# A change to a kernel

A Trainium2 kernel in raw Bass. Each change is traced through the code before it is run; then its result is given, and at the end why.

## The inputs

From the reference program:

~~~python
D_MODEL = 1024
BATCH = 1
SEQ = 256
DEPTH = 2
HEAD_DIM = 64
D_ATTN = D_MODEL // 2
ATTN_HEADS = D_ATTN // HEAD_DIM
Q_BLOCK = 128
D_CONV = D_MODEL // 4
CONV_K = 3
D_POOL = D_MODEL // 4
POOL_WINDOWS = (2, 4, 8, 16)
POOL_GROUPS = len(POOL_WINDOWS)
POOL_GROUP_DIM = D_POOL // POOL_GROUPS
POOL_OUT_DIM = D_MODEL // POOL_GROUPS
N_BRANCHES = 3
D_FF = -(-8 * D_MODEL // (3 * 256)) * 256
EPS = 1e-6
IN_SIZES = (D_ATTN, D_ATTN, D_ATTN, ATTN_HEADS, D_CONV, D_CONV, D_CONV, D_POOL, N_BRANCHES * D_MODEL)
D_IN = sum(IN_SIZES)
IN_SPLITS = tuple(int(v) for v in np.cumsum(IN_SIZES)[:-1])
N_MIXERS = 2
N_MLA_LAYERS = (DEPTH + 1) // 2
N_DIL_LAYERS = DEPTH // 2
MLA_HEADS = 16
MLA_NOPE = 64
MLA_ROPE = 32
MLA_QK = MLA_NOPE + MLA_ROPE
MLA_V = 64
Q_LORA = 3 * D_MODEL // 8
KV_LORA = D_MODEL // 4
MLA_IN = Q_LORA + KV_LORA + MLA_ROPE
ROPE_THETA = 10000.0
DIL_GROUPS = ((128, 1), (512, 4), (2048, 16))
N_DIL_GROUPS = len(DIL_GROUPS)
DIL_HEADS = 16
N_MOD = 6
def setup_inputs(seed=0):
    out = dict(first_inputs(seed))
    for name, value in second_inputs(seed + 1).items():
        if name != "x":
            out[name + "_2"] = value
    return out
def setup_inputs(seed=0):
    import zlib
    import numpy as np
    out = dict(_drawn_inputs(seed))
    spreads = {}
    factors = {'q_norm_g': 8.0,
     'k_norm_g': 8.0,
     'norm_ffn_g': 3.127,
     'norm_mix_2': 8.0,
     'norm_mlp_2': 2.954,
     'mla_g_qa_2': 8.0,
     'mla_w_qb_2': 3.361,
     'mla_g_kva_2': 8.0,
     'mla_g_q_2': 8.0,
     'mla_g_k_2': 8.0,
     'dil_g_q_2': 8.0,
     'dil_g_k_2': 8.0,
     'rel_bias_2': 8.0}
    for name, (base, spread) in spreads.items():
        noise = np.random.default_rng([zlib.crc32(name.encode()), seed]).standard_normal(out[name].shape)
        drawn = base * np.exp(spread * noise) if base else spread * noise
        out[name] = jnp.asarray(drawn.astype(out[name].dtype))
    for name, factor in factors.items():
        out[name] = (out[name] * factor).astype(out[name].dtype)
    return out
~~~

## The kernel

This version passes the check below. Parts that the changes do not touch are left out, as marked.

~~~python
from contextlib import ExitStack
import concourse.bass as bass
from concourse import mybir
F32 = mybir.dt.float32
F32R = mybir.dt.float32r
BF16 = mybir.dt.bfloat16
I32 = mybir.dt.int32
ALU = mybir.AluOpType
ACT = mybir.ActivationFunctionType
AX = mybir.AxisListType.X
P = 128
S = 256
TT = S // P
D = 1024
DK = D // P
DEPTH = 2
# ... lines 17 to 21 left out
NF1 = FF1 // 256
# ... lines 23 to 33 left out
PAD = 16
DIL = ((128, 1), (512, 4), (2048, 16))
NEG = -1e30
RAW = 3
# ... lines 38 to 44 stand in the diff
    edges = list(range(1, 9)) + _FAR
    steps = [(-1e9, 15)]
    for b in range(14, -1, -1):
        steps.append((float(-(edges[b] - 1)), b))
# ... lines 49 to 79 left out
def block_pair(nc, ins, out):
    A = ins
    with ExitStack() as ctx:
        def sem(name):
            return ctx.enter_context(nc.semaphore(name))
        def sb(name, shape, dt=F32, at=None):
            return (at or ctx).enter_context(nc.sbuf_tensor(name, shape, dt))
# ... lines 87 to 97 left out
        ones = sb("ones", [P, 1])
        mhalf = sb("mhalf", [P, 32])
        ss, ms, rstd = (sb(n, [P, 2, 32]) for n in ("ss", "ms", "rstd"))
        NA_ROWS, NB_ROWS = 105, 108
        colA, colB = sb("colA", [P, NA_ROWS]), sb("colB", [P, NB_ROWS])
        fb = sb("fb", [H1, DEPTH])
        csil = sb("csil", [P, DK])
        mods = sb("mods", [P, DEPTH, 48])
        gain2 = sb("gain2", [P, DEPTH, 2, DK])
# ... lines 107 to 114 left out
        def c_mix2(l): return 48 + 8 * l
        def c_mlp2(l): return 64 + 8 * l
        def c_conv(l, j): return 80 + 6 * l + 2 * j
        C_COND, C_QA, C_KVA = 92, 100, 103
        def b_ada(l): return 48 * l
# ... lines 120 to 147 left out
            mg = gates[:, 2 * DK:3 * DK, :]
            mt = [sb(f"mt{i}", [P, 2, S], at=ph) for i in range(2)]
        with ExitStack() as ph:
            sqf = sb("sqf", [P, D], at=ph)
# ... lines 152 to 158 stand in the diff
            hi16, lo16 = sb("hi16", [96, S], at=ph), sb("lo16", [96, S], at=ph)
            ihi, ilo = sb("ihi", [96, S], I32, ph), sb("ilo", [96, S], I32, ph)
            relk, relq = sb("relk", [96, S], at=ph), sb("relq", [96, S], at=ph)
            thr = sb("thr", [96, 1], at=ph)
# ... lines 163 to 189 left out
        with ExitStack() as ph:
# ... lines 191 to 197 left out
            gbc = sb("gbc", [P, D], at=ph)
            gy1 = [sb(f"gy1_{i}", [P, TT, 256], at=ph) for i in range(2)]
        with ExitStack() as ph:
            sqp = sb("sqp", [P, D], at=ph)
            xnp = sb("xnp", [P, TT, D], at=ph)
# ... lines 203 to 208 stand in the diff
        s_w, s_a, s_acc = sem("projection_summed"), sem("attention_summed"), sem("down_chunk_added")
        drained = [sem(f"bank_drained{i}") for i in range(WB + AB)]
        s_rows, s_const, s_set = sem("rows_loaded"), sem("constants_loaded"), sem("memsets_done")
        s_cols, s_ropein, s_rope = sem("columns_ready"), sem("angles_ready"), sem("rope_ready")
        s_x = sem("x_loaded")
        s_ss, s_ms, s_rstd, s_xn = sem("squares_summed"), sem("mean_square_ready"), sem("rstd_ready"), sem("x_normed")
        s_hhi, s_hlo = sem("h_high_ready"), sem("h_low_ready")
        s_sq = sem("head_squares_ready")
        s_z, s_zt, s_cum = sem("forget_logit_ready"), sem("forget_softplus_ready"), sem("forget_sum_ready")
        s_cv, s_cvhi, s_cvlo = sem("conv_ready"), sem("conv_high_ready"), sem("conv_low_ready")
        s_pd = sem("pool_ready")
        s_logit, s_nmax, s_exp, s_prob = (sem(n) for n in ("logits_ready", "row_max_ready", "exp_ready", "probs_ready"))
        s_athi, s_atlo = sem("attn_high_ready"), sem("attn_low_ready")
        s_hidhi, s_hidlo = sem("hidden_high_ready"), sem("hidden_low_ready")
        s_ada = [sem(f"ada_arrived{i}") for i in range(AR)]
        s_adaused, s_adasum, s_csil = sem("ada_piece_used"), sem("ada_summed"), sem("cond_ready")
        s_bin, s_bprep, s_step, s_g = sem("bias_inputs_loaded"), sem("bias_prep"), sem("bucket_steps_ready"), sem("steps_built")
        s_bout, s_bld = sem("bias_stored"), [sem(f"bias_loaded{i}") for i in range(2)]
        s_mods, s_latn, s_q96, s_sq96 = sem("mods_ready"), sem("latent_normed"), sem("heads_normed"), sem("head96_squares")
# ... lines 228 to 233 stand in the diff
        chunks, chunk_at, names = [], {}, []
        def chunk(name, src):
            chunk_at[name] = len(chunks)
            names.append(name)
            chunks.append(src)
        def kmajor(w, c0, n):
            return w[:, c0:c0 + n].rearrange("(k p) n -> p k n", p=P)
        for l in range(DEPTH):
            w_in = A["w_in"][l]
            chunk(("F", l), kmajor(w_in, F_AT, P))
            for n, c0 in (("Q", 0), ("K", DA), ("V", 2 * DA)):
# ... lines 245 to 297 left out
        def full(eng, name):
            s, n, b, _ = jobs[name]
            eng.wait_ge(s, n)
            return bank[b]
        def drain_sem(name):
            return drained[jobs[name][2]]
        def emptied(eng, name):
            _, _, b, k = jobs[name]
            eng.wait_ge(drained[b], k)
        block = ctx.enter_context(nc.Block())
        @block.tensor
        def _(pe):
            n = {"w": 0, "a": 0, "acc": 0, "c": 0}
            ended = {"w": 0, "a": 0}
            def begin(kind, name):
                j, nb = n[kind], (WB if kind == "w" else AB)
                n[kind] += 1
                b = j % nb + (WB if kind == "a" else 0)
                if j >= nb:
                    pe.wait_ge(drained[b], j // nb)
                jobs[name] = (kind, None, b, j // nb + 1)
                return bank[b]
            def end(ins, name):
                kind, _, b, k = jobs[name]
                s = s_w if kind == "w" else s_a
                ins.then_inc(s, 1)
                ended[kind] += 1
                jobs[name] = (s, ended[kind], b, k)
# ... lines 326 to 358 left out
            def norm(e, xn):
                pe.wait_ge(s_xn, 2 * e + 2)
# ... lines 361 to 381 left out
            def ffn_down(key, c, accs, nf, hid0):
# ... lines 383 to 385 left out
                for t in range(TT):
                    for half in range(2):
                        for k in range(2):
                            m = mm3(accs[2 * t + half][:, :], aT_hi[:, sl + k, P * t:P * t + P],
                                    aT_lo[:, sl + k, P * t:P * t + P], w[0][:, k, 512 * half:512 * half + 512],
                                    w[1][:, k, 512 * half:512 * half + 512], c == 0 and k == 0, c == nf - 1 and k == 1)
                n["acc"] += 1
                m.then_inc(s_acc, 1)
                chunk_done.append((s_acc, n["acc"]))
                if c == nf - 1:
# ... lines 396 to 401 stand in the diff
                w = weights(("F", l))
                bk = begin("w", ("F", l))
                for k in range(DK):
                    m = mm3(bk[:, 0:S], w[0][:, k, :], w[1][:, k, :], hT_hi[:, k, :], hT_lo[:, k, :], k == 0, k == DK - 1)
                end(m, ("F", l))
# ... lines 407 to 493 left out
                accs = None
                for c in range(NF1 + 1):
                    if c < NF1:
# ... lines 497 to 500 left out
                        for u in range(3 * c, min(3 * c + 3, NU)):
                            pe.wait_ge(s_g, NU * l + u + 1)
                            bk = begin("w", ("B", l, u))
# ... lines 504 to 506 left out
                            end(m, ("B", l, u))
                    if c:
                        if c == 1:
# ... lines 510 to 521 stand in the diff
                        kk = col0 + 4 * half + k
                        m = pe.matmul(bk[:, P * k:P * k + P], mods[:, i, kk:kk + 1].broadcast_to([P, P]), ident[:, :],
                                      start=True, stop=True)
                    end(m, ("gb", e, half))
# ... lines 526 to 532 left out
            def mlp(i):
# ... lines 534 to 536 left out
                accs = None
                for c in range(NF2 + 1):
# ... lines 539 to 542 left out
                    if c:
                        if c == 1:
                            accs = [begin("a", ("M2", i, "sum", q)) for q in range(4)]
# ... lines 546 to 575 left out
            for i in range(MH + 2):
# ... lines 577 to 583 left out
                if 1 <= i <= MH:
                    u = unitm(i - 1)
                    pe.wait_ge(s_prob, u + 1)
                    bk = begin("a", ("T", u))
# ... lines 588 to 591 left out
                    end(m, ("T", u))
                if i >= 2:
                    u = unitm(i - 2)
                    emptied(pe, ("T", u))
                    pt = PTm[u % 2]
                    head_out(u, ("O", u // 2), lambda kt, h=i - 2: Vm[:, kt, 64 * h:64 * h + 64],
# ... lines 598 to 603 stand in the diff
                todo = []
                for g in range(NG):
                    for m3 in range(3):
                        w = weights(("D", j, g, m3))
                        token_major(("D", j, g, m3), w, 0, 256, hT_hi, hT_lo, 0, DK)
                        used(("D", j, g, m3))
# ... lines 610 to 612 left out
                        if m3 < 2:
                            todo.append((8 + 6 * j + 2 * g + m3, ("D", j, g, m3)))
# ... lines 615 to 618 left out
                for i in range(HB + 1):
# ... lines 620 to 628 left out
                    if 1 <= i <= HB:
                        u = unitd(HB * j + i - 1)
                        pe.wait_ge(s_prob, u + 1)
                        for g in range(NG):
                            bk = begin("a", ("T", u, g))
                            for kt in range(TT):
                                for t in range(TT):
                                    c0 = S * g + P * kt
# ... lines 637 to 650 left out
        for l in range(DEPTH):
            row_loads += [(rowA[c_mix(l):c_mix(l) + 8, :], rows_of(A["norm_mix_g"][l])),
# ... lines 653 to 657 left out
                          (rowB[b_ada(l):b_ada(l) + 48, :], rows_of(A["ada_b_2"][l]))]
# ... lines 659 to 665 left out
                          (rowB[B_K1:B_K1 + 2, half:half + 64], A["k_norm_g"]),
                          (rowB[B_DQ:B_DQ + 3, half:half + 64], A["dil_g_q_2"][0]),
                          (rowB[B_DK:B_DK + 3, half:half + 64], A["dil_g_k_2"][0])]
        assert len(row_loads) == N_ROWS_DMA
# ... lines 670 to 681 stand in the diff
                if c >= RAW:
                    sp.wait_ge(s_lo, c - RAW + 1)
                sp.dma_start(view(raw[c % RAW], c), src).then_inc(s_raw[c % RAW], 16)
                if name[0] == "PX":
                    l = name[1]
                    if l:
                        sp.wait_ge(jobs[("YP", l - 1, 3)][0], jobs[("YP", l - 1, 3)][1])
                    sp.dma_start(poolw[:, :, :], A["pool_w"][l].rearrange("(a b) c d -> (b c) a d", b=2))\
                      .then_inc(s_poolw, 16)
                if name[0] == "DN":
# ... lines 692 to 699 stand in the diff
            sp.wait_ge(s_out, 16)
        @block.gpsimd
        def _(pool):
            steps = [0]
            def link(ins):
                steps[0] += 1
                ins.then_inc(s_pc, 1)
                pool.wait_ge(s_pc, steps[0])
            pool.memset(rowB[:, :], 0.0).then_inc(s_set0, 1)
            pool.memset(ones[:, :], 1.0).then_inc(s_set, 1)
            pool.memset(mhalf[:, :], -0.5).then_inc(s_set, 1)
            pool.wait_ge(s_set, 2)
            e = [0]
            def rsqrt(w):
                i = e[0]
# ... lines 715 to 720 stand in the diff
                    rsqrt(TT * 4)
                emptied(pool, ("PX", l))
                for b in (pu, s2, s4):
# ... lines 724 to 727 left out
                link(pool.tensor_tensor(s2[:, :, 1:n], pu[:, :, 1:n], pu[:, :, 0:n - 1], ALU.add))
                link(pool.tensor_tensor(s4[:, :, 2:n], s2[:, :, 2:n], s2[:, :, 0:n - 2], ALU.add))
                link(pool.tensor_tensor(s8[:, 4:n], s4[:, 1, 4:n], s4[:, 1, 0:n - 4], ALU.add))
                link(pool.tensor_tensor(s16[:, 8:n], s8[:, 8:n], s8[:, 0:n - 8], ALU.add))
                for dst, src, i, p0 in ((pd, s2[:, 0, :], 0, 0), (pd, s4[:, 0, :], 0, 64),
                                        (pd, s8[:, :], 1, 0), (pd, s16[:, :], 1, 64)):
# ... lines 734 to 764 stand in the diff
            rsqrt(TT)
        @block.scalar
        def _(act):
            steps, split_next = [0], [0]
            def link(ins):
                steps[0] += 1
                ins.then_inc(s_ac, 1)
                act.wait_ge(s_ac, steps[0])
            def split_ahead(name, ahead=2):
                while split_next[0] <= min(chunk_at[name] + ahead, len(chunks) - 1):
# ... lines 775 to 790 left out
            act.activation(colA[:, :], bank[jobs["colA"][2]][:, 0:NA_ROWS], ACT.Copy).then_inc(drain_sem("colA"), 1)
            full(act, "colB")
            act.activation(colB[:, :], bank[jobs["colB"][2]][:, 0:NB_ROWS], ACT.Copy).then_inc(drain_sem("colB"), 1)
            emptied(act, "colB")
            act.activation(csil[:, :], colA[:, C_COND:C_COND + 8], ACT.Silu).then_inc(s_csil, 1)
# ... lines 796 to 825 left out
            def exps(u, src, dst, segs, scale, wait_logits, drain=None):
# ... lines 827 to 830 left out
                for t, (a, b) in enumerate(segs):
                    ins = act.activation(dst(a, b), src(a, b), ACT.Exp, bias=nmax[:, u % 2, t:t + 1], scale=scale,
                                         accum_out=zsum[:, u % 2, t:t + 1])
                    ins.then_inc(s_exp, 1)
# ... lines 835 to 837 left out
            for l in range(DEPTH):
# ... lines 839 to 847 left out
                def qk_out(i):
# ... lines 849 to 852 left out
                    act.activation(dst[:, 2 * c:2 * c + 2, :], bk[:, :].rearrange("p (a s) -> p a s", a=2), ACT.Copy,
                                   scale=col).then_inc(drain_sem(("qkT", r)), 1)
# ... lines 855 to 859 left out
                for c in range(2):
                    split_ahead(("V", l, c))
                    bk = full(act, ("V", l, c))
                    act.activation(V1[:, :, 256 * c:256 * c + 256], bk[:, :].rearrange("p (t n) -> p t n", t=TT), ACT.Copy)\
                       .then_inc(drain_sem(("V", l, c)), 1)
                    if c == 0:
                        qk_out(3)
                for nm in ("PX", "CX", "CC", "CB"):
# ... lines 868 to 872 left out
                    act.activation(dst, bk[:, :].rearrange("p (a s) -> p a s", a=2), ACT.Copy)\
                       .then_inc(drain_sem((nm, l)), 1)
                g = 0
                def gate(c):
                    split_ahead(("G", l, c))
                    bk = full(act, ("G", l, c))
                    act.activation(gates[:, 2 * c:2 * c + 2, :], bk[:, :].rearrange("p (a s) -> p a s", a=2), ACT.Tanh,
                                   scale=0.5).then_inc(drain_sem(("G", l, c)), 1)
                for i in range(H1 + 2):
# ... lines 882 to 887 left out
                    if 1 <= i <= H1:
                        u = unit1(l, i - 1)
                        bk = full(act, ("T", u))
                        act.activation(PT1[u % 2][:, :], bk[:, 0:3 * P], ACT.Copy).then_inc(drain_sem(("T", u)), 1)
# ... lines 892 to 912 left out
                act.wait_ge(s_xn, 2 * (2 * l + 1) + 2)
# ... lines 914 to 925 left out
                for c in range(NF1 + 1):
                    if c < NF1:
# ... lines 928 to 931 left out
                        act.activation(sg[c % 2][:, :, :], bk[:, :].rearrange("p (a s) -> p a s", a=2), ACT.Silu)\
                           .then_inc(drain_sem(("GT", l, c)), 1)
# ... lines 934 to 944 left out
            def gate_rows(e, dst):
                for half in range(2):
                    bk = full(act, ("gb", e, half))
                    act.activation(dst[:, 512 * half:512 * half + 512], bk[:, :], ACT.Copy)\
                       .then_inc(drain_sem(("gb", e, half)), 1)
# ... lines 950 to 952 left out
            def mlp(i):
# ... lines 954 to 956 left out
                for c in range(NF2 + 1):
                    if c < NF2:
# ... lines 959 to 962 left out
                        act.activation(rl[c % 2][:, :, :], bk[:, :].rearrange("p (a s) -> p a s", a=2), ACT.Relu)\
                           .then_inc(drain_sem(("M1", i, c)), 1)
                        act.wait_ge(s_hid32, NF2 * i + c + 1)
                        if c >= 3:
                            act.wait_ge(*chunk_done[chunk_at[("M2", i, c - 3)]])
# ... lines 968 to 973 left out
            for c in range(3):
# ... lines 975 to 977 left out
                act.activation(lat[:, :, 256 * c:256 * c + w], bk[:, :].rearrange("p (t n) -> p t n", t=TT)[:, :, 0:w],
                               ACT.Copy).then_inc(drain_sem(("LI", c)), 1)
            emptied(act, ("LI", 0))
            emptied(act, ("LI", 1))
            for t in range(TT):
                for n, (a, b) in enumerate(((0, QL), (QL, QL + KVL))):
                    ins = act.activation(sq96[:, a:b], lat[:, t, a:b], ACT.Square,
                                         accum_out=ss[:, 0, 2 * t + n:2 * t + n + 1])
                    if (t, n) == (1, 1):
                        ins.then_inc(s_latss, 1)
# ... lines 988 to 990 left out
            for c in range(4):
                split_ahead(("QB", c))
                for t in range(TT):
                    bk = full(act, ("QB", c, t))
                    act.activation(q96[:, t, 384 * c:384 * c + 384], bk[:, 0:384], ACT.Copy)\
                       .then_inc(drain_sem(("QB", c, t)), 1)
# ... lines 997 to 1002 left out
            def turned96(what, dst, col):
                for hp in range(MH // 2):
                    bk = full(act, (what, hp))
                    act.activation(dst[:, 2 * hp:2 * hp + 2, :], bk[0:MQK, :].rearrange("p (a s) -> p a s", a=2),
                                   ACT.Copy, scale=col).then_inc(drain_sem((what, hp)), 1)
            squares96(0)
            turned96("qT", qTm, gq8[0:MQK, 5:6])
            for c in range(2):
                split_ahead(("KV", c), 2)
                for t in range(TT):
                    for half in range(2):
# ... lines 1014 to 1020 left out
                        act.activation(Vm[:, t, 64 * h0:64 * h0 + 256].rearrange("p (h n) -> p h n", h=4),
                                       v[:, :, MNOPE:P], ACT.Copy).then_inc(drain_sem(nm), 1)
            squares96(1)
            turned96("kT", kTm, colB[0:MQK, B_MK:B_MK + 1])
            for i in range(MH + 2):
# ... lines 1026 to 1035 left out
                if 1 <= i <= MH:
                    u = unitm(i - 1)
                    bk = full(act, ("T", u))
                    act.activation(PTm[u % 2][:, :, :], bk[:, :].rearrange("p (a s) -> p a s", a=2), ACT.Copy)\
                       .then_inc(drain_sem(("T", u)), 1)
# ... lines 1041 to 1053 left out
            for j in range(4):
                todo = []
                def qk_out(r, g, m3):
                    bk = full(act, ("qkT", r))
                    dst, col = (qTd, gq8[:, 2 + g:3 + g]) if m3 == 0 else (kTd, colB[:, B_DK + g:B_DK + g + 1])
                    act.activation(dst[:, g, :, :], bk[:, :].rearrange("p (a s) -> p a s", a=2), ACT.Copy,
                                   scale=col).then_inc(drain_sem(("qkT", r)), 1)
                for b in range(2):
                    bias_load(HB * j + b)
                for g in range(NG):
                    for m3 in range(3):
# ... lines 1065 to 1069 left out
                        else:
                            bk = full(act, nm)
                            act.activation(Vd[:, g, :, :], bk[:, :].rearrange("p (t n) -> p t n", t=TT), ACT.Copy)\
                               .then_inc(drain_sem(nm), 1)
# ... lines 1074 to 1077 left out
                for i in range(HB + 1):
# ... lines 1079 to 1085 left out
                    if 1 <= i <= HB:
                        u = unitd(HB * j + i - 1)
                        for g in range(NG):
                            bk = full(act, ("T", u, g))
                            act.activation(PTd[:, g, :, :], bk[:, :].rearrange("p (a s) -> p a s", a=2), ACT.Copy)\
                               .then_inc(drain_sem(("T", u, g)), 1)
# ... lines 1092 to 1100 left out
        def _(dve):
            steps, split_next, e = [0], [0], [0]
            def link(ins):
                steps[0] += 1
                ins.then_inc(s_dc, 1)
                dve.wait_ge(s_dc, steps[0])
# ... lines 1107 to 1113 left out
            def rms(src, width, n):
                i = e[0]
                e[0] += 1
                dve.tensor_scalar(ms[:, i % 2, 0:width], src, 1.0 / n, EPS, ALU.mult, ALU.add).then_inc(s_ms, 1)
                dve.wait_ge(s_rstd, i + 1)
                return rstd[:, i % 2, :]
            def norm(ev, xn):
                dve.wait_ge(s_ss, 2 * ev + 2)
                r = rms(ss[:, 0, 0:TT], TT, D)
                for t in range(TT):
                    dve.tensor_scalar(xn[:, t, :], x[:, t, :], r[:, t:t + 1], None, ALU.mult).then_inc(s_xn, 1)
            def bias_out(l, u):
# ... lines 1126 to 1130 left out
                dve.tensor_tensor(stage[:, :, k0:k0 + 8].rearrange("p (g h) k -> p g h k", g=NG),
                                  bk[:, 0:8 * NG * DH].rearrange("p (k g h) -> p g h k", k=8, g=NG),
                                  dmask[:, :, 8 * u:8 * u + 8].unsqueeze(2).broadcast_to([P, NG, DH, 8]), ALU.add)\
                   .then_inc(drain_sem(nm), 1)
# ... lines 1135 to 1143 left out
            def norm_out(names, gain, shift, tiles):
                for kp, nm in enumerate(names):
                    bk = full(dve, nm)
                    w = min(2, tiles - 2 * kp)
                    for i in range(w):
                        k = 2 * kp + i
                        b = bk[:, S * i:S * i + S]
                        if shift is None:
                            ins = dve.tensor_scalar(h32[kp % 2][:, i, :], b, gain(k), None, ALU.mult)
                        else:
                            ins = dve.tensor_scalar(h32[kp % 2][:, i, :], b, gain(k), shift(k), ALU.mult, ALU.add)
                        if i < w - 1:
                            link(ins)
                    ins.then_inc(drain_sem(nm), 1)
                    h_low(h32[kp % 2][:, 0:w, :], hT_lo[:, 2 * kp:2 * kp + w, :], hT_hi[:, 2 * kp:2 * kp + w, :])
            def head_norm(job, r, sqbuf, buf):
# ... lines 1160 to 1167 left out
                dve.tensor_tensor(buf[:, :, :].rearrange("p t (h n) -> p (t h) n", n=HD),
                                  bk[:, :].rearrange("p (a n) -> p a n", n=HD),
                                  rr[:, 0:8].unsqueeze(2).broadcast_to([P, 8, HD]), ALU.mult)\
                   .then_inc(drain_sem(job), 1)
            def probs(u, p, segs):
                dve.wait_ge(s_exp, 2 * u + 2)
                link(dve.reciprocal(rz[:, u % 2, :], zsum[:, u % 2, :]))
                for t, (a, b) in enumerate(segs):
                    ins = dve.tensor_scalar(p(t, a, b), p(t, a, b), rz[:, u % 2, t:t + 1], None, ALU.mult)
                    if t == 0:
                        link(ins)
                ins.then_inc(s_prob, 1)
            def at_low(pair, k):
                bk = full(dve, ("O", pair))
                dve.tensor_copy(h32[pair % 2][:, 0, :], bk[:, 0:S]).then_inc(drain_sem(("O", pair)), 1)
# ... lines 1183 to 1197 left out
            c1 = 6.28125
# ... lines 1199 to 1203 left out
            link(dve.scalar_tensor_tensor(out=ang[:, 2, :], in0=ang[:, 1, :], scalar=-c1, in1=ang[:, 0, :], op0=ALU.mult, op1=ALU.add))
            link(dve.scalar_tensor_tensor(out=ang[:, 0, :], in0=ang[:, 1, :], scalar=-c2, in1=ang[:, 2, :], op0=ALU.mult, op1=ALU.add))
            link(dve.scalar_tensor_tensor(out=ang[:, 2, :], in0=ang[:, 1, :], scalar=-c3, in1=ang[:, 0, :], op0=ALU.mult, op1=ALU.add))
            def wrap(dst, src):
                link(dve.tensor_scalar(ang[:, 5, :], src, two_pi / 2, -two_pi, ALU.is_gt, ALU.mult))
                link(dve.tensor_tensor(ang[:, 5, :], ang[:, 5, :], src, ALU.add))
                link(dve.tensor_scalar(dst, ang[:, 5, :], -two_pi / 2, two_pi, ALU.is_lt, ALU.mult))
                link(dve.tensor_tensor(dst, dst, ang[:, 5, :], ALU.add))
                link(dve.tensor_scalar(dst, dst, 3.1415925, -3.1415925, ALU.min, ALU.max))
            wrap(ang[:, 3, :], ang[:, 2, :])
            link(dve.tensor_scalar(ang[:, 0, :], ang[:, 2, :], two_pi / 4, None, ALU.add))
# ... lines 1215 to 1220 stand in the diff
                norm_out([("nrm", 2 * l, kp) for kp in range(4)], lambda k: colA[:, c_mix(l) + k:c_mix(l) + k + 1], None, DK)
                split_ahead(("F", l))
                bk = full(dve, ("F", l))
                dve.tensor_scalar(zf[:, :], bk[0:H1, 0:S], fb[:, l:l + 1], None, ALU.add).then_inc(drain_sem(("F", l)), 1)
# ... lines 1225 to 1229 left out
                dve.tensor_tensor_scan(ncum[:, :], mf[:, :], zero8[:, :], 0.0, ALU.add, ALU.add).then_inc(s_cum, 1)
# ... lines 1231 to 1241 left out
                dve.tensor_tensor(zc[:, :, 2:], bk[:, :].rearrange("p (a s) -> p a s", a=2), cxs[:, :, :], ALU.mult)\
                   .then_inc(drain_sem(("CC", l)), 1)
# ... lines 1244 to 1257 left out
                for i in range(H1 + 2):
                    if i < H1:
# ... lines 1260 to 1263 left out
                        for t, (a, b) in enumerate(segs):
                            ins = dve.tensor_tensor_reduce(L1[u % 2][:, a:b], bk[:, a:b], causal[:, a:b], 1.0, NEG,
# ... lines 1266 to 1268 left out
                        ins.then_inc(drain_sem(("S", u)), 1)
# ... lines 1270 to 1292 left out
                for gi in range(4):
                    bk = full(dve, ("YP", l, gi))
                    for i in range(2):
                        k = 2 * gi + i
                        ins = dve.tensor_scalar(mt[gi % 2][:, i, :], bk[:, S * i:S * i + S],
# ... lines 1298 to 1300 left out
                    ins.then_inc(drain_sem(("YP", l, gi)), 1)
# ... lines 1302 to 1305 left out
                for br, what in ((1, "YC"), (0, "YA")):
                    for jp in range(4):
# ... lines 1308 to 1312 left out
                        dve.scalar_tensor_tensor(out=mt[jp % 2][:, :, :], in0=gt, scalar=1.0,
                                                 in1=bk[:, :].rearrange("p (a s) -> p a s", a=2), op0=ALU.add,
                                                 op1=ALU.mult).then_inc(drain_sem(nm), 1)
                        emptied(dve, nm)
                        m2 = mg[:, 2 * jp:2 * jp + 2, :]
                        ins = dve.tensor_tensor(m2, m2, mt[jp % 2][:, :, :], ALU.add)
                        if br:
                            link(ins)
                        else:
                            ins.then_inc(s_mg, 1)
                            h_low(m2, hT_lo[:, 2 * jp:2 * jp + 2, :], hT_hi[:, 2 * jp:2 * jp + 2, :], 0.5)
                for c in range(4):
# ... lines 1325 to 1328 left out
                    dve.tensor_tensor(xs, xs, bk[:, :].rearrange("p (t n) -> p t n", t=TT), ALU.add).then_inc(drain_sem(nm), 1)
# ... lines 1330 to 1341 left out
                dve.tensor_copy(dres[:, 0, :], bk[0:96, 0:NG * DH]).then_inc(drain_sem(("steps", l)), 1)
# ... lines 1343 to 1348 left out
                for c in range(NF1 + 1):
                    if c < NF1:
# ... lines 1351 to 1365 left out
                        dve.tensor_tensor(h32[c % 2][:, :, :], bk[:, :].rearrange("p (a s) -> p a s", a=2), sg[c % 2][:, :, :],
                                          ALU.mult).then_inc(drain_sem(nm), 1)
                        emptied(dve, nm)
                        dve.wait_ge(s_hidhi, NF1 * l + c + 1)
# ... lines 1370 to 1375 left out
                for q in range(4):
                    nm = ("DN", l, "sum", q)
                    t, half = divmod(q, 2)
                    bk = full(dve, nm)
# ... lines 1380 to 1394 stand in the diff
                         lambda k: mods[:, i, 24 * which + k:24 * which + k + 1], DK)
            def wo(i):
                emptied(dve, ("gb", 2 * i, 1))
                emptied(dve, ("gb", 2 * i, 0))
                for c in range(4):
# ... lines 1400 to 1404 left out
                    dve.tensor_tensor(y[:, :, :], bk[:, :].rearrange("p (t n) -> p t n", t=TT),
                                      rows[:, 256 * c:256 * c + 256].unsqueeze(1).broadcast_to([P, TT, 256]), ALU.mult)\
                       .then_inc(drain_sem(nm), 1)
                    emptied(dve, nm)
# ... lines 1409 to 1414 stand in the diff
                    if c < NF2:
                        nm = ("M1", i, c)
                        split_ahead(nm)
# ... lines 1418 to 1420 left out
                        dve.wait_ge(s_hidhi, 2 * NF1 + NF2 * i + c + 1)
                        sl = 2 * (c % 3)
                        dve.tensor_tensor(aT_lo[:, sl:sl + 2, :], h32[c % 2][:, :, :], aT_hi[:, sl:sl + 2, :].bitcast(F32),
# ... lines 1424 to 1429 stand in the diff
                    t, half = divmod(q, 2)
                    bk = full(dve, nm)
                    dve.tensor_tensor(gy2[:, :], bk[:, :], gbc2[:, 512 * half:512 * half + 512], ALU.mult)\
                       .then_inc(drain_sem(nm), 1)
                    emptied(dve, nm)
                    xs = x[:, t, 512 * half:512 * half + 512]
                    ins = dve.tensor_tensor(xs, xs, gy2[:, :], ALU.add)
                    if i == DEPTH - 1:
                        ins.then_inc(s_final, 1)
# ... lines 1439 to 1449 left out
            for t in range(TT):
                for n, (a, b) in enumerate(((0, QL), (QL, QL + KVL))):
                    ins = dve.tensor_scalar(latn[:, t, a:b], lat[:, t, a:b], r[:, 2 * t + n:2 * t + n + 1], None, ALU.mult)
                    if (t, n) != (1, 1):
                        link(ins)
            ins.then_inc(s_latn, 1)
            norm_out([("latT", kp) for kp in range(3)],
                     lambda k: colA[:, C_QA + k:C_QA + k + 1], None, 5)
            def rotate(src, dst, heads):
                cb = cosn[:, :, :].unsqueeze(2).broadcast_to([P, TT, heads, 16])
# ... lines 1460 to 1477 left out
            def norm96(n):
                for t in range(TT):
                    dve.wait_ge(s_sq96, 2 * n + t + 1)
                    dve.tensor_reduce(ss[:, 1, MH * t:MH * t + MH], sq96[:, :].rearrange("p (h n) -> p h n", h=MH), AX,
                                      ALU.add).then_inc(s_sum96, 1)
# ... lines 1483 to 1497 left out
            for i in range(MH + 2):
                if i < MH:
# ... lines 1500 to 1504 left out
                    dve.reciprocal(rz[:, u % 2, :], zsum[:, u % 2, :]).then_inc(drain_sem(("S", u)), 1)
# ... lines 1506 to 1508 left out
                    dve.tensor_scalar(pm[:, 1, :], pm[:, 1, :], rz[:, u % 2, 1:2], None, ALU.mult).then_inc(s_prob, 1)
                if i >= 2 and i % 2:
                    pair = unitm(i - 2) // 2
# ... lines 1512 to 1517 stand in the diff
                    for m3 in range(3):
                        split_ahead(("D", j, g, m3))
                        if m3 < 2:
                            r = 8 + 6 * j + 2 * g + m3
                            head_norm(("D", j, g, m3), r, sqh2[r % 2], qn2[r % 2])
                for i in range(HB + 1):
                    if i < HB:
# ... lines 1525 to 1529 left out
                        for g in range(NG):
                            bk = full(dve, ("S", u, g))
                            dve.tensor_tensor(Ld[u % 2][:, :, S * g:S * g + S], bk[:, :].rearrange("p (t k) -> p t k", t=TT),
                                              biasb[bload % 2][:, :, S * g:S * g + S], ALU.add)\
                               .then_inc(drain_sem(("S", u, g)), 1)
# ... lines 1535 to 1562 left out
~~~

## The check

Each version is built for the chip and then run in the instruction-level simulator with its race detector on. The run must end, and the outputs must be finite and agree with the reference within bounds. A version can fail by a data race, a semaphore race, a deadlock, NaN or inf, wrong values, a read of memory that it has not written, or a refusal by the build. The simulator fills memory that was never written with NaN and refuses most reads of bytes that still belong to an earlier tile. The race detector takes semaphore waits and drains, with what follows from them, as order. Queue order serves between TensorE's matmuls and transposes, except in the row-tile case below; on another engine it does not order a compute instruction's write after an earlier compute instruction's read, whatever the distance. It also counts as data races, when nothing orders them, two engines on one PSUM bank and 32-partition quadrant, reads included; two matmuls from different row tiles of one tiling mode into one bank and quadrant; and two Pool instructions in which different Q7 cores both read or both write the same 16 partitions, the cores being counted from each operand's start partition. A wait on an engine's compute instruction covers its earlier compute instructions. Most reads of SBUF or PSUM bytes last written under another tensor's name are refused, padding included.

## Change 1, to the kernel above

~~~diff
--- before.py
+++ after.py
@@ -38,7 +38,7 @@
 SPL = 3
 WB, AB = 3, 5
 AR = 3
-NP_ADA = 48
+NP_ADA = 24
 NU = S // 8
 _FAR = [15, 27, 50, 91, 166, 305, 559]
 def bucket_steps():
@@ -152,7 +152,7 @@
             xnf = sb("xnf", [P, TT, D], at=ph)
             ada_raw = [sb(f"ada_raw{i}", [P, D], at=ph) for i in range(AR)]
             ada_tmp = [sb(f"ada_tmp{i}", [P, D], at=ph) for i in range(2)]
-            ada_acc = sb("ada_acc", [P, 6 * D], at=ph)
+            ada_acc = sb("ada_acc", [P, 3 * D], at=ph)
             sg = [sb(f"sg{i}", [P, 2, S], at=ph) for i in range(2)]
             dmask = sb("dmask", [P, NG, S], at=ph)
             posb = sb("posb", [96, S], I32, ph)
@@ -203,6 +203,10 @@
             rl = [sb(f"rl{i}", [P, 2, S], at=ph) for i in range(2)]
             gbc2 = sb("gbc2", [P, D], at=ph)
             gy2 = sb("gy2", [P, 512], at=ph)
+            ada_raw2 = [sb(f"ada_raw2_{i}", [P, D], at=ph) for i in range(AR)]
+            ada_tmp2 = [sb(f"ada_tmp2_{i}", [P, D], at=ph) for i in range(2)]
+            ada_acc2 = [sb(f"ada_acc2_{i}", [P, 3 * D], at=ph) for i in range(2)]
+            ada_rawv = [sb(f"ada_rawv{i}", [P, D], at=ph) for i in range(2)]
         bank = [ctx.enter_context(nc.psum_tensor(f"bank{i}", [P, 512], F32)) for i in range(WB + AB)]
         s_raw = [sem(f"raw_arrived{i}") for i in range(RAW)]
         s_hi, s_lo = sem("high_part_ready"), sem("low_part_ready")
@@ -228,6 +232,8 @@
         s_poolw, s_set0, s_freq = sem("pool_weights_loaded"), sem("rows_cleared"), sem("frequencies_loaded")
         s_final, s_latss, s_hn = sem("result_ready"), sem("latent_squares_summed"), sem("head_squares_summed")
         s_roped, s_sum96, s_hid32 = sem("heads_rotated"), sem("head96_squares_summed"), sem("hidden_ready")
+        s_adav = [sem(f"ada_arrived_vector{i}") for i in range(2)]
+        s_adastep = sem("ada_vector_step")
         s_x2, s_mg = sem("x_updated"), sem("branches_merged")
         s_dc, s_ac, s_pc = sem("vector_step"), sem("scalar_step"), sem("pool_step")
         s_out = sem("out_stored")
@@ -396,6 +402,11 @@
                     for q in range(4):
                         nm = (key[0], key[1], "sum", q)
                         jobs[nm] = (s_acc, n["acc"]) + jobs[nm][2:]
+            def mod_columns(h, acc):
+                bk = begin("w", ("mod", h))
+                for k in range(24):
+                    m = pe.matmul(bk[:, k:k + 1], acc[:, P * k:P * k + P], ones[:, :], start=True, stop=True)
+                end(m, ("mod", h))
             for l in range(DEPTH):
                 norm(2 * l, xn1)
                 pe.wait_ge(s_hlo, h_done[("nrm", 2 * l)])
@@ -510,12 +521,9 @@
                             accs = [begin("a", ("DN", l, "sum", q)) for q in range(4)]
                         ffn_down(("DN", l), c - 1, accs, NF1, NF1 * l)
                 pe.wait_ge(s_adasum, l + 1)
-                bk = begin("w", ("mod", l))
-                for k in range(48):
-                    m = pe.matmul(bk[:, k:k + 1], ada_acc[:, P * k:P * k + P], ones[:, :], start=True, stop=True)
-                end(m, ("mod", l))
+                mod_columns(l, ada_acc)
             def gate_rows(e, col0, i):
-                pe.wait_ge(s_mods, i + 1)
+                pe.wait_ge(s_mods, 2 * i + (2 if col0 >= 24 else 1))
                 for half in range(2):
                     bk = begin("w", ("gb", e, half))
                     for k in range(4):
@@ -598,6 +606,10 @@
                              [(0, pt[:, 0, :], 0), (1, pt[:, 1, :], 0)])
             wo(0)
             mlp(0)
+            pe.wait_ge(s_adasum, 3)
+            mod_columns(2, ada_acc2[0])
+            pe.wait_ge(s_adastep, NP_ADA)
+            mod_columns(3, ada_acc2[1])
             norm(6, xnd)
             pe.wait_ge(s_hlo, h_done[("nrm", 6)])
             for j in range(4):
@@ -670,12 +682,18 @@
         @block.sync
         def _(sp):
             sp.dma_start(x[:, :, :], A["x"][0].rearrange("(t p) d -> p t d", p=P)).then_inc(s_x, 16)
-            def ada_piece(q):
-                if q >= AR:
-                    sp.wait_ge(s_adaused, q - AR + 1)
-                k, cb = divmod(q % NP_ADA, 6)
-                sp.dma_start(ada_raw[q % AR][:, :], A["ada_w_2"][q // NP_ADA, P * k:P * k + P, D * cb:D * cb + D])\
-                  .then_inc(s_ada[q % AR], 16)
+            def ada_src(h, q):
+                k, cb = divmod(q, 3)
+                return A["ada_w_2"][h // 2, P * k:P * k + P, D * (3 * (h % 2) + cb):D * (3 * (h % 2) + cb) + D]
+            def ada_piece(n):
+                if n >= AR:
+                    sp.wait_ge(s_adaused, n - AR + 1)
+                h, q = divmod(n, NP_ADA)
+                sp.dma_start((ada_raw2 if h == 2 else ada_raw)[n % AR][:, :], ada_src(h, q)).then_inc(s_ada[n % AR], 16)
+            def ada_piece_v(q):
+                if q >= 2:
+                    sp.wait_ge(s_adastep, q - 1)
+                sp.dma_start(ada_rawv[q % 2][:, :], ada_src(3, q)).then_inc(s_adav[q % 2], 16)
             ada_next = 0
             for c, src in enumerate(chunks):
                 name = names[c]
@@ -692,8 +710,16 @@
                     l, r = name[1:]
                     if r == 0:
                         sp.wait_ge(s_xn, 2 * (2 * l + 1) + 2)
-                    while ada_next < NP_ADA * l + (NP_ADA * (r + 1)) // NF1:
+                    while ada_next < NP_ADA * l + min(NP_ADA, 3 * (r + 1)):
                         ada_piece(ada_next)
+                        ada_next += 1
+                if name[:2] == ("M2", 0):
+                    r = name[2]
+                    if r == 0:
+                        sp.wait_ge(s_xn, 2 * 5 + 2)
+                    while ada_next < 2 * NP_ADA + min(NP_ADA, 2 * (r + 1)):
+                        ada_piece(ada_next)
+                        ada_piece_v(ada_next - 2 * NP_ADA)
                         ada_next += 1
             sp.wait_ge(s_final, 4)
             sp.dma_start(out[0].rearrange("(t p) d -> p t d", p=P), x[:, :, :]).then_inc(s_out, 16)
@@ -715,6 +741,24 @@
                 e[0] += 1
                 pool.wait_ge(s_ms, i + 1)
                 pool.tensor_tensor(rstd[:, i % 2, 0:w], ms[:, i % 2, 0:w], mhalf[:, 0:w], ALU.pow).then_inc(s_rstd, 1)
+            def ada_half(h, raws, tmps, accs):
+                for q in range(NP_ADA):
+                    n = NP_ADA * h + q
+                    k, cb = divmod(q, 3)
+                    pool.wait_ge(s_ada[n % AR], 16 * (n // AR + 1))
+                    acc = accs[:, D * cb:D * cb + D]
+                    w = raws[n % AR]
+                    if k == 0:
+                        pool.tensor_scalar(acc, w[:, :], csil[:, k:k + 1], None, ALU.mult).then_inc(s_adaused, 1)
+                        continue
+                    t = tmps[q % 2]
+                    pool.tensor_scalar(t[:, :], w[:, :], csil[:, k:k + 1], None, ALU.mult).then_inc(s_adaused, 1)
+                    pool.wait_ge(s_adaused, n + 1)
+                    ins = pool.tensor_tensor(acc, acc, t[:, :], ALU.add)
+                    if q < NP_ADA - 1:
+                        link(ins)
+                    else:
+                        ins.then_inc(s_adasum, 1)
             for l in range(DEPTH):
                 rsqrt(TT)
                 for _ in range(4):
@@ -734,31 +778,17 @@
                     link(pool.tensor_tensor(dst[p0:p0 + 64, i, :], src[p0:p0 + 64, PAD:], invcount[p0:p0 + 64, i, :], ALU.mult))
                 pool.tensor_tensor(pd[:, :, :], pd[:, :, :], pu[:, :, PAD:], ALU.subtract).then_inc(s_pd, 1)
                 rsqrt(TT)
-                pool.wait_ge(s_csil, 1)
-                if l:
-                    full(pool, ("mod", l - 1))
-                for q in range(NP_ADA):
-                    qa = NP_ADA * l + q
-                    k, cb = divmod(q, 6)
-                    pool.wait_ge(s_ada[qa % AR], 16 * (qa // AR + 1))
-                    acc = ada_acc[:, D * cb:D * cb + D]
-                    w = ada_raw[qa % AR]
-                    if k == 0:
-                        pool.tensor_scalar(acc, w[:, :], csil[:, k:k + 1], None, ALU.mult).then_inc(s_adaused, 1)
-                        continue
-                    t = ada_tmp[q % 2]
-                    pool.tensor_scalar(t[:, :], w[:, :], csil[:, k:k + 1], None, ALU.mult).then_inc(s_adaused, 1)
-                    pool.wait_ge(s_adaused, qa + 1)
-                    ins = pool.tensor_tensor(acc, acc, t[:, :], ALU.add)
-                    if q < NP_ADA - 1:
-                        link(ins)
-                    else:
-                        ins.then_inc(s_adasum, 1)
+                if l == 0:
+                    pool.wait_ge(s_csil, 1)
+                else:
+                    full(pool, ("mod", 0))
+                ada_half(l, ada_raw, ada_tmp, ada_acc)
             rsqrt(TT)
             rsqrt(4)
             rsqrt(32)
             rsqrt(32)
             rsqrt(TT)
+            ada_half(2, ada_raw2, ada_tmp2, ada_acc2[0])
             rsqrt(TT)
             for _ in range(24):
                 rsqrt(TT * 4)
@@ -1215,6 +1245,17 @@
             wrap(ang[:, 4, :], ang[:, 0, :])
             dve.tensor_copy(ang[:, 5, 0:1], ang[:, 4, 0:1]).then_inc(s_ropein, 1)
             dve.wait_ge(s_rope, 2)
+            def mods_half(h):
+                i, which = divmod(h, 2)
+                bk = full(dve, ("mod", h))
+                c0 = 24 * which
+                dve.tensor_tensor(mods[:, i, c0:c0 + 24], bk[:, 0:24], colB[:, b_ada(i) + c0:b_ada(i) + c0 + 24], ALU.add)\
+                   .then_inc(drain_sem(("mod", h)), 1)
+                emptied(dve, ("mod", h))
+                c1 = (c_mix2, c_mlp2)[which](i)
+                dve.scalar_tensor_tensor(out=gain2[:, i, which, :], in0=mods[:, i, c0 + 8:c0 + 16], scalar=1.0,
+                                         in1=colA[:, c1:c1 + 8], op0=ALU.add, op1=ALU.mult).then_inc(s_mods, 1)
+                dve.wait_ge(s_mods, h + 1)
             for l in range(DEPTH):
                 split_ahead(("F", l), 1 if l == 0 else 2)
                 norm(2 * l, xn1)
@@ -1380,15 +1421,7 @@
                     xs = x[:, t, 512 * half:512 * half + 512]
                     dve.tensor_tensor(xs, xs, bk[:, :], ALU.add).then_inc(drain_sem(nm), 1)
                 dve.wait_ge(s_bout, 16 * NG * NU // 4 * (l + 1))
-                bk = full(dve, ("mod", l))
-                dve.tensor_tensor(mods[:, l, :], bk[:, 0:48], colB[:, b_ada(l):b_ada(l) + 48], ALU.add)\
-                   .then_inc(drain_sem(("mod", l)), 1)
-                emptied(dve, ("mod", l))
-                link(dve.scalar_tensor_tensor(out=gain2[:, l, 0, :], in0=mods[:, l, 8:16], scalar=1.0,
-                                              in1=colA[:, c_mix2(l):c_mix2(l) + 8], op0=ALU.add, op1=ALU.mult))
-                dve.scalar_tensor_tensor(out=gain2[:, l, 1, :], in0=mods[:, l, 32:40], scalar=1.0,
-                                         in1=colA[:, c_mlp2(l):c_mlp2(l) + 8], op0=ALU.add, op1=ALU.mult).then_inc(s_mods, 1)
-                dve.wait_ge(s_mods, l + 1)
+                mods_half(l)
             def norm2(ev, i, which, xn):
                 norm(ev, xn)
                 norm_out([("nrm", ev, kp) for kp in range(4)], lambda k: gain2[:, i, which, k:k + 1],
@@ -1409,6 +1442,16 @@
                     xs = x[:, :, 256 * c:256 * c + 256]
                     link(dve.tensor_tensor(xs, xs, y[:, :, :], ALU.add))
                 dve.tensor_copy(mx[:, 0, :], mx[:, 0, :]).then_inc(s_x2, 1)
+            def ada_step(q):
+                k, cb = divmod(q, 3)
+                dve.wait_ge(s_adav[q % 2], 16 * (q // 2 + 1))
+                acc, w = ada_acc2[1][:, D * cb:D * cb + D], ada_rawv[q % 2][:, :]
+                if q >= 3:
+                    dve.wait_ge(s_adastep, q - 2)
+                    ins = dve.scalar_tensor_tensor(out=acc, in0=w, scalar=csil[:, k:k + 1], in1=acc, op0=ALU.mult, op1=ALU.add)
+                else:
+                    ins = dve.tensor_scalar(acc, w, csil[:, k:k + 1], None, ALU.mult)
+                ins.then_inc(s_adastep, 1)
             def mlp(i):
                 norm2(5 + 2 * i, i, 1, xnp)
                 for c in range(NF2 + 1):
@@ -1424,6 +1467,9 @@
                                           ALU.subtract).then_inc(s_hidlo, 1)
                     if c:
                         split_ahead(("M2", i, c - 1))
+                    if i == 0 and c >= 2:
+                        for q in range(2 * (c - 2), min(2 * (c - 2) + 2, NP_ADA)):
+                            ada_step(q)
                 emptied(dve, ("gb", 2 * i + 1, 1))
                 for q in range(4):
                     nm = ("M2", i, "sum", q)
@@ -1512,6 +1558,8 @@
                     at_low(pair, pair % 8)
             wo(0)
             mlp(0)
+            mods_half(2)
+            mods_half(3)
             norm2(6, 1, 0, xnd)
             for j in range(4):
                 for g in range(NG):
~~~

### Trace

1. The hunks, in order.
- `NP_ADA` goes from 48 pieces per layer to 24 pieces per half.
- `ada_acc` shrinks from 24 KiB to 12 KiB per partition.
- The MLP phase gains `ada_raw2` (3 x 4 KiB), `ada_tmp2` (2 x 4), `ada_acc2` (2 x 12) and `ada_rawv` (2 x 4), 52 KiB in all.
- New semaphores are `s_adav[0..1]` and `s_adastep`.
- PE: `mod_columns(h, acc)` writes 24 columns of a `w` bank. `gate_rows` waits on a count per half. Halves 2 and 3 come after `mlp(0)`.
- SP: pieces are renumbered into thirds of a half. Half 2 goes to `ada_raw2` and half 3 to `ada_rawv`, both issued at the `("M2", 0, r)` chunks.
- Pool: `ada_half` runs for h = 0, 1, and for h = 2 after the fifth-event `rsqrt`.
- DVE: `mods_half(h)` is new, `ada_step(q)` sits inside `mlp(0)`, and `mods_half(2)` and `mods_half(3)` precede `norm2(6)`.

2. Space. The printed MLP-phase buffers are `sqp` 4, `xnp` 8, `rl` 4, `gbc2` 4, `gy2` 2, then 52 new: 74 KiB. The FFN phase before the change held at least `sqf` 4, `xnf` 8, raw 12, tmp 8, acc 24, `sg` 4, `dmask` 3 and about 7 of 1 KiB rows, so 70 KiB, plus unprinted ones. The new phase is about the size of one that already fitted. Some lines of the FFN phase, and of the buffers outside the phases, are left out, so the total cannot be formed; nothing points to an overflow.

3. Are the halves matched to the columns? `ada_src(h, q)` takes layer `h // 2`, rows `P*k`, column block `3*(h % 2) + cb`. Half 0 gives layer 0 columns 0..3071, which are mods columns 0..23. `mods_half(0)` writes `mods[:, 0, 0:24]`, half 1 writes 24:48, and halves 2 and 3 do so for layer 1. The scale gains come from `c0 + 8:c0 + 16`, that is 8:16 and 32:40, as before. `gate_rows` waits for 1, 2, 3 or 4 according to `i` and `col0 >= 24`, and `s_mods` rises by one per half in that order. The values agree.

4. Pool piece counts. Piece n waits for `s_ada[n % 3] >= 16*(n//3 + 1)`. For n = 48 that is 272 = 17 x 16, and pieces 0, 3, ..., 48 are 17 DMAs. SP issues piece n after `s_adaused >= n - 2`, so piece n-3 has been consumed and each semaphore has one DMA in flight. Last piece n = 71: slot 2, wait 384 = 24 x 16. `s_adasum` reaches 3 after half 2, which is what PE asks for. These counts hold.

5. Reuse of `ada_acc` by half 1. Pool waits on `full(pool, ("mod", 0))`, a PE increment on the last matmul that reads half 0. That closes the overwrite.

6. DVE accumulation. `ada_step(q)` for q >= 3 waits for `s_adastep >= q - 2`, which covers step q-3, the last writer of the same third. `s_adav[q % 2]` is waited at 16*(q//2 + 1). `csil` on DVE is ordered through the Pool wait on `s_csil`, then `s_adasum`, PE, and `mods_half(0)`. The operand forms (SBUF tensors with a [P,1] scalar) are legal on DVE.

7. Can SP stall on the new waits? SP works through the chunks in order: raw DMA for chunk c, then the pieces tied to it, then chunk c+1. The pieces at `("M2", 0, r)` run `while ada_next < 2 * NP_ADA + min(NP_ADA, 2 * (r + 1))`.
- r = 0: `ada_next` 48 and 49, q = 0 and 1. `ada_piece_v` has no wait since q < 2.
- r = 1: q = 2 needs `s_adastep >= 1`, and q = 3 needs `s_adastep >= 2`.
SP therefore cannot issue the chunk after `("M2", 0, 1)` until `ada_step(0)` and `ada_step(1)` have completed. Call the index of `("M2", 0, 1)` X; chunk X+1 is behind these waits.

8. When does DVE run `ada_step(0)`? The condition is `if i == 0 and c >= 2`, with q from `2 * (c - 2)`, so steps 0 and 1 belong to trip c = 2. Before them in that trip stands, under `if c:`, `split_ahead(("M2", i, c - 1))`, that is `split_ahead(("M2", 0, 1))`. The name says it splits beyond the named chunk. The scalar engine's definition is printed: `ahead=2`, looping while `split_next[0] <= chunk_at[name] + ahead`. DVE's own definition is left out, but its call `split_ahead(("F", l), 1 if l == 0 else 2)` shows the same second argument. With any look-ahead of one or more, DVE must first take the low part of chunk X+1, which needs `raw` of X+1 to have arrived.

9. Does the scalar engine reach the same point, in case DVE's default were 0? In trip c = 2 DVE also needs `("M1", 0, 2)` and `s_hidhi` for it, given by the scalar engine after the Relu of that job. If the chunk order is M1(2), M2(1), M1(3), the scalar look-ahead of 2 from M1(2) reaches X+1. If M2(1) stands before M1(2), then M1(2) itself lies beyond X. The exact order and the scalar call in `mlp` are in left-out lines, but either natural order asks for X+1 before the Relu.

10. The cycle. SP waits for `s_adastep >= 1` before issuing X+1. DVE waits for X+1 to be loaded and split before `ada_step(0)`. `s_adastep` has no other incrementer. Pool's half 2 cannot help, since it touches only `s_adaused` and `s_adasum`. PE then also stops for weights.
Might SP have issued X+1 earlier? The raw ring has three slots, but issue is in program order and the pieces stand at the end of chunk X's trip, so no.
The FFN pieces do not share this fault: their only consumer is Pool, which takes no part in the splitting.

11. Other places, briefly. Extra `w` banks for `("mod", 2)` and `("mod", 3)` are drained by `mods_half`, placed in the same order on PE and DVE. The dilated phase overlays the new buffers; `norm2(6)` on DVE follows both `full` waits. Scalar-side first writes there are in left-out lines. These are later than the stall anyway.

12. Weighing. The values, counts and aliasing that can be seen are sound. The stall in steps 7 to 10 is independent of timing, rests on a printed loop position and printed waits, and depends on the unseen lines only for a look-ahead of at least one. The forecast is a deadlock in the first MLP: SP at the pieces of `("M2", 0, 1)`, DVE before `ada_step(0)`.

Verdict before the run: it deadlocks (chance of passing: 9 in 100).

### Result

The version deadlocked.

~~~text
DeadlockException: Deadlock detected!
simulate(): machine quiescent with 18 timeline(s) still parked — deadlock:
  core 0 I-13433: parked on SemWait { wait: SyncWait { sync_type: semaphore, id: 173, ant_name: Some("ada_vector_step"), wait_mode: sem_ge_imm, wait_value: Some(1), wait_reg: None }, receive_overhead_ns: 0 }
  core 0 I-14044: parked on SemWait { wait: SyncWait { sync_type: semaphore, id: 145, ant_name: Some("ada_arrived0"), wait_mode: sem_ge_imm, wait_value: Some(288), wait_reg: None }, receive_overhead_ns: 35 }
  core 0 I-15482: parked on SemWait { wait: SyncWait { sync_type: semaphore, id: 100, ant_name: Some("raw_arrived0"), wait_mode: sem_ge_imm, wait_value: Some(784), wait_reg: None }, receive_overhead_ns: 4 }
  core 0 I-18179: parked on SemWait { wait: SyncWait { sync_type: semaphore, id: 103, ant_name: Some("high_part_ready"), wait_mode: sem_ge_imm, wait_value: Some(145), wait_reg: None }, receive_overhead_ns: 7 }
[cut]
~~~

## Trying a fix

Steps 7 to 10 found this: `ada_vector_step` >= 1 is piece 2's wait at `("M2", 0, 1)`, and `raw_arrived0` >= 784 asks for chunk 144, held behind it. The message is cut. Moving the steps two trips earlier frees SP under either likely chunk order.

~~~diff
--- before.py
+++ after.py
@@ -1468,6 +1468,6 @@
                     if c:
                         split_ahead(("M2", i, c - 1))
-                    if i == 0 and c >= 2:
-                        for q in range(2 * (c - 2), min(2 * (c - 2) + 2, NP_ADA)):
+                    if i == 0:
+                        for q in range(2 * c, min(2 * c + 2, NP_ADA)):
                             ada_step(q)
                 emptied(dve, ("gb", 2 * i + 1, 1))
~~~

The pieces at `("M2", 0, r)` now need only the steps of DVE trip r - 1, whose chunks are likely all issued by then; trip r itself needs those pieces, and SP can reach them. All 24 steps end by trip 11. The risk is a later race the stall hid: scalar writes or bias loads of the dilated phase over `ada_acc2`, in left-out lines. A pass is somewhat more likely than not. Chance of passing: 66 in 100.

The patched version passed the check.

The run confirms that the stall is gone and that the space and the later lines hold; it was not run on a chip. The patch cures the fault: the wait and its count stay, and the steps come two trips earlier. It gives up no buffer, and the steps stay inside `mlp(0)`. The chunk order and the look-ahead remain guesses at left-out lines. No other printed place needs mending.

## Why change 1 failed

The deciding rule comes from the code: SP executes its waits in program order, so a load that waits for its consumer holds back every later load. Before the change the pieces waited, apart from the `s_xn` wait at r = 0, only for `s_adaused`, which Pool raises without needing a later weight chunk. A chip would hang too; the Trainium skill's page on debugging hangs names unsatisfiable semaphore waits as a usual cause.

The trace in hindsight. Steps 7, 8 and 10 decided it, and the cycle that they found holds. Step 10 is false in one detail: Pool's half 2 does not touch only `s_adaused` and `s_adasum`, since `link` in `ada_half` also raises `s_pc`; that count does not free SP either. Recounted: 52 and 74 KiB in step 2; 272 and 384 in step 4; waits 1 and 2 in step 7. The vector engine's own `split_ahead`, the chunk order and the scalar call were left out; steps 8 and 9 marked that. The parked waits settle that an engine asked for a chunk that had not been issued; they name neither the engine nor the call. The pass of the patched version settles the open space total of step 2, since its buffers are unchanged. It shows no fault in the left-out scalar lines of step 11. No second fault showed.

To carry over. When a load with a wait on its consumer is put into an in-order issue stream, check whether the consumer must first wait, directly or through another engine, for a later load of the same stream, counting the look-ahead of every split call that precedes it.
